# A change to a kernel

A Trainium2 kernel in raw Bass. Each change is traced through the code before it is run; then its result is given, and at the end why.

## The inputs

From the reference program:

~~~python
D_MODEL = 1024
BATCH = 1
SEQ = 512
DEPTH = 1
LRU_WIDTH = D_MODEL // 2
LRU_BLOCKS = 8
LRU_BLOCK = LRU_WIDTH // LRU_BLOCKS
CONV_WIDTH = 4
LRU_C = 8.0
NSA_HEADS = 8
HEAD_DIM = 64
NSA_WIDTH = NSA_HEADS * HEAD_DIM
NSA_KV_HEADS = 2
NSA_GROUP = NSA_HEADS // NSA_KV_HEADS
KV_WIDTH = NSA_KV_HEADS * HEAD_DIM
N_BRANCH = 3
CMP_STRIDE = 16
CMP_BLOCK = 2 * CMP_STRIDE
CMP_HIDDEN = 256
SEL_BLOCK = 64
SEL_TOPK = 16
WINDOW = 512
Q_BLOCK = 128
SEL_Q_CHUNK = 16
MIX_WIDTH = LRU_WIDTH + NSA_WIDTH
IN_SPLITS = (LRU_WIDTH, LRU_WIDTH, NSA_WIDTH, KV_WIDTH, KV_WIDTH, KV_WIDTH, KV_WIDTH, KV_WIDTH, KV_WIDTH, N_BRANCH * NSA_HEADS, NSA_WIDTH)
IN_WIDTH = sum(IN_SPLITS)
ATTN_SCALE = HEAD_DIM ** -0.5
NEG_INF = -1e30
FORCE = 1e6
EPS = 1e-6
kernel_name = 'hymba_rglru_nsa_alibi_adaln_block'
~~~

The reference program's inputs, by name, type and shape:

~~~text
x: float32 [1, 512, 1024]
c: float32 [1, 1024]
w_ada: float32 [1, 1024, 3072]
b_ada: float32 [1, 3072]
norm_g: float32 [1, 1024]
w_in: float32 [1, 1024, 2840]
conv_w: float32 [1, 4, 512]
conv_b: float32 [1, 512]
w_rg_a: float32 [1, 8, 64, 64]
b_rg_a: float32 [1, 512]
w_rg_x: float32 [1, 8, 64, 64]
b_rg_x: float32 [1, 512]
lru_lambda: float32 [1, 512]
cmp_pos_k: float32 [1, 32, 64]
cmp_w1_k: float32 [1, 2048, 256]
cmp_w2_k: float32 [1, 256, 64]
cmp_pos_v: float32 [1, 32, 64]
cmp_w1_v: float32 [1, 2048, 256]
cmp_w2_v: float32 [1, 256, 64]
g_q: float32 [1, 64]
g_k_cmp: float32 [1, 64]
g_k_slc: float32 [1, 64]
g_k_win: float32 [1, 64]
g_out_lru: float32 [1, 512]
g_out_nsa: float32 [1, 512]
w_out: float32 [1, 1024, 1024]
~~~

## The kernel

This version passes the check below. Parts that the changes do not touch are left out, as marked.

~~~python
import concourse.bass as bass
from concourse import mybir
ALU = mybir.AluOpType
ACT = mybir.ActivationFunctionType
AX = mybir.AxisListType
F32 = mybir.dt.float32
F32R = mybir.dt.float32r
I32 = mybir.dt.int32
P = 128
S = 512
D = 1024
T = S // P
KC = D // P
LRU = 512
CT = LRU // P
H = 8
KV = 2
G = H // KV
HD = 64
TAPS = 4
LRU_C = 8.0
CW = 32
NCMP = 31
MASKED = -1e30
EPS = 1e-6
SCALE = HD ** -0.5
SLOPES = [2.0 ** (-8.0 * (h + 1) / H) for h in range(H)]
UNITS = T * 2 * H
GELU_A, GELU_B = 0.7978845608028654, 0.044715
MAGIC = float(0x5F3759DF)
C_XLRU, C_ZLRU, C_Q, C_KCMP, C_KSLC, C_VSLC, C_KWIN, C_VWIN, C_GATE, C_ZNSA = 0, 512, 1024, 1536, 1792, 1920, 2048, 2176, 2304, 2328
NG = 24
R_CW, R_CB, R_BA, R_BX, R_LAM, R_GL, R_GN, ROWS = 0, 4, 5, 6, 7, 8, 9, 10
Q_GQ, Q_GS, Q_GW, Q_GC, Q_POSK, Q_POSV, QROWS = 0, 1, 2, 3, 4, 20, 36
PIECES = ([("in", C_XLRU, 512, k) for k in (0, 4)] + [("in", C_KCMP, 256, 0)]
          + [("in", c, 512, k) for c in (C_KSLC, C_Q, C_ZNSA, C_ZLRU) for k in (0, 4)]
          + [("out", 512 * half, 512, ct) for ct in (0, 4) for half in (0, 1)])
NP = len(PIECES)
PX, PC, PKV, PQ, PZN, PZL, PO = 0, 2, 3, 5, 7, 9, 11
RAW, HL = 3, 2
ITEMS = ([("ada", k) for k in range(KC)]
         + [("w", p) for p in range(4)] + [("gate", 0), ("w", 4), ("gate", 1), ("w", 5), ("gate", 2), ("w", 6), ("gate", 3)]
         + [("w", p) for p in range(7, NP)])
ITEM_OF = {it: n for n, it in enumerate(ITEMS)}
def build(nc, x, c, w_ada, b_ada, norm_g, w_in, conv_w, conv_b, w_rg_a, b_rg_a, w_rg_x, b_rg_x, lru_lambda,
# ... lines 46 to 52 left out
    def region(size):
        at = top[0]
        top[0] = at + (size + 31) // 32 * 32
        return at
    def sb(name, shape, at, dt=F32):
        return nc.alloc_sbuf_tensor_at(name, shape, dt, offset=at)
# ... lines 59 to 73 left out
    lru_x = sb("lru_x", [P, CT, S + 3], r_x1)
    lru_h = sb("lru_h", [P, CT, S], r_x1 + 8256)
    z_silu = sb("z_silu", [P, T, S], r_x2 + 8192)
    xT = sb("xT", [P, KC, S], r_x2)
    lru_c = sb("lru_c", [P, CT, S], r_x2)
    lru_d = sb("lru_d", [P, CT, S], r_x2 + 8192)
    yl_hi = sb("yl_hi", [P, CT, S], r_x2, F32R)
    yl_lo = sb("yl_lo", [P, CT, S], r_x1 + 8256, F32R)
# ... lines 82 to 112 left out
    gl_r = sb("gl_r", [P, 2 * CW], r_cs + 1280)
    v_blk = sb("v_blk", [P, KV, G * HD], r_vb)
    g_bc = sb("g_bc", [P, D], r_gb)
    def small(name, shape, dt=F32):
        n = 1
        for d in shape[1:]:
            n *= d
        return sb(name, shape, region(4 * n), dt)
    early = [r_v]
    def start_small(name, shape):
        at, n = early[0], 1
        for d in shape[1:]:
            n *= d
        early[0] = at + (4 * n + 31) // 32 * 32
        return sb(name, shape, at)
# ... lines 128 to 148 left out
    ps = nc.alloc_psum_tensor("ps", [P, 8, 512], F32)
    names = {}
    def sem(name):
        names[name] = nc.alloc_semaphore(name)
        return names[name]
    rows_in, c_in, small_in, w24_in, bd_in, w2_in, bg_in, w1_in, xres_in, stored = [sem(n) for n in (
        "rows_in", "c_in", "small_in", "w24_in", "bd_in", "w2_in", "bg_in", "w1_in", "xres_in", "stored")]
    x_in = [sem(f"x_in{t}") for t in range(T)]
    raw_in = [sem(f"raw_in{n}") for n in range(RAW)]
    (pool_setup, dve_setup, c_tanh, c_ready, cols_done, cols_ready, ssx_ready, rsx_ready, xn_ready, xt_psum, xt_ready,
     ada_used, ada_mm, ada_sum, shift_acc, hi_first, gacc_ready, s1_ready, h_full, h_hi_ready, h_ready, hi_done, lo_first, lo_done, piece_done, tile_done, z_done, gate_used) = [sem(n) for n in (
        "pool_setup", "dve_setup", "c_tanh", "c_ready", "cols_done", "cols_ready", "ssx_ready", "rsx_ready", "xn_ready", "xt_psum",
        "xt_ready", "ada_used", "ada_mm", "ada_sum", "shift_acc", "hi_first", "gacc_ready", "s1_ready", "h_full", "h_hi_ready", "h_ready", "hi_done", "lo_first", "lo_done", "piece_done",
        "tile_done", "z_done", "gate_used")]
    (w24_hi_ready, w24_ready, g24_done, g24_tanh, g24_turned, gates_ready, lam_exp, lam_ready, lru_x_ready, xc_ready, rg_mm,
     rg_tanh, ix_ready, a_ready, one_less_a2, sqrt_ready, lru_in, lru_h_ready, lru_sq, lru_sum, lru_ss, ssl_ready, rsl_ready,
     zl_tanh, yl_full, yl_hi_ready, yl_ready) = [sem(n) for n in (
        "w24_hi_ready", "w24_ready", "g24_done", "g24_tanh", "g24_turned", "gates_ready", "lam_exp", "lam_ready", "lru_x_ready",
        "xc_ready", "rg_mm", "rg_tanh", "ix_ready", "a_ready", "one_less_a2", "sqrt_ready", "lru_in", "lru_h_ready", "lru_sq",
        "lru_sum", "lru_ss", "ssl_ready", "rsl_ready", "zl_tanh", "yl_full", "yl_hi_ready", "yl_ready")]
    (cx_ready, hid_mm, gl_sq, gl_poly, gl_tanh, gl_ready, cw2_mm, kc_sq, kc_ss, kc_full, kc_hi, kc_ready, vc_ready,
     kv_sq, k_sum, q_sum, kn_ready, v_hi, v_ready, kt_mm, k_hi, k_lo, k_ready, q_sq, qn_ready, gate_mm, gate_bc) = [sem(n) for n in (
        "cx_ready", "hid_mm", "gl_sq", "gl_poly", "gl_tanh", "gl_ready", "cw2_mm", "kc_sq", "kc_ss", "kc_full", "kc_hi",
        "kc_ready", "vc_ready", "kv_sq", "k_sum", "q_sum", "kn_ready", "v_hi", "v_ready", "kt_mm", "k_hi", "k_lo", "k_ready", "q_sq",
        "qn_ready", "gate_mm", "gate_bc")]
    (bias_d, bias_h, bias_s, bias_ready, bias_m_ready, qt_mm, q_hi, q_st_ready, cs_mm, cs_sub, cs_biased, cp_ready, ct_mm, cpt_ready, cpv_mm, o_init,
     scores_done, biased, probs, pt_done, pt_hi_done, pt_lo_done, pv_done, o_scaled, o_added,
     zn_tanh, zn_ready, n_sq, y_ready, yt_mm, yn_hi_done, yn_ready, out_mm, out_gated, out_added, part_mm, part_ready, res_added,
     pchain, dchain, achain) = [sem(n) for n in (
        "bias_d", "bias_h", "bias_s", "bias_ready", "bias_m_ready", "qt_mm", "q_hi", "q_st_ready", "cs_mm", "cs_sub", "cs_biased", "cp_ready", "ct_mm",
        "cpt_ready", "cpv_mm", "o_init", "scores_done", "biased", "probs", "pt_done", "pt_hi_done", "pt_lo_done",
        "pv_done", "o_scaled", "o_added", "zn_tanh", "zn_ready", "n_sq", "y_ready", "yt_mm", "yn_hi_done",
        "yn_ready", "out_mm", "out_gated", "out_added", "part_mm", "part_ready", "res_added", "pchain", "dchain", "achain")]
    def bank(b):
        return ps[:, b, :]
    def tile_wait(eng, p0, t):
        if t == T - 1:
            eng.wait_ge(piece_done, p0 + 2)
        else:
            eng.wait_ge(tile_done, 3 * (PX, PKV, PQ).index(p0) + t + 1)
    def z_wait(eng, g):
        if g % T == T - 1:
            eng.wait_ge(piece_done, PZN + 2 * (g // T + 1))
        else:
            eng.wait_ge(z_done, (T - 1) * (g // T) + g % T + 1)
    def score_bank(u):
        return bank((4, 2)[u % 2])
    def turned_bank(u):
        return bank((5, 3)[u % 2])
    def item_wait(eng, it):
        n = ITEM_OF[it]
        eng.wait_ge(raw_in[n % RAW], 16 * (n // RAW + 1))
    def raw_of(it):
        return raw[ITEM_OF[it] % RAW]
    def piece_cols(p):
        return PIECES[p][2]
    def wv(t, p):
        return t[:].rearrange("p (k n) -> p k n", n=piece_cols(p))
    def row_loads(sp):
        sp.dma_start(rows_a[R_CW:R_CW + TAPS, :], conv_w[0]).then_inc(rows_in, 16)
        for r, v in ((R_CB, conv_b), (R_BA, b_rg_a), (R_BX, b_rg_x), (R_LAM, lru_lambda), (R_GL, g_out_lru), (R_GN, g_out_nsa)):
            sp.dma_start(rows_a[r:r + 1, :], v).then_inc(rows_in, 16)
        for r, v in ((Q_GQ, g_q), (Q_GS, g_k_slc), (Q_GW, g_k_win), (Q_GC, g_k_cmp)):
            sp.dma_start(rows_b[r:r + 1, :].rearrange("o (e d) -> o e d", e=2),
                         v.unsqueeze(1).broadcast_to([1, 2, HD])).then_inc(rows_in, 16)
        for r, v in ((Q_POSK, cmp_pos_k), (Q_POSV, cmp_pos_v)):
            sp.dma_start(rows_b[r:r + 16, :], v[0].rearrange("(j e) d -> j (e d)", e=2)).then_inc(rows_in, 16)
    def small_loads(sp):
        sp.dma_start(w24[:], w_in.rearrange("(p k) n -> p k n", k=KC)[:, :, C_GATE:C_GATE + NG]).then_inc(w24_in, 16)
        for rep in range(2):
            sp.dma_start(w2k[:, :, rep * HD:rep * HD + HD], w2_dram[0].rearrange("(k p) n -> p k n", p=P)).then_inc(w2_in, 16)
        sp.dma_start(w2v[:], w2_dram[1].rearrange("(k p) n -> p k n", p=P)).then_inc(w2_in, 16)
        sp.wait_ge(pool_setup, 2)
        for m, w in enumerate((w_rg_a, w_rg_x)):
            for e in range(2):
                sp.dma_start(bd[e * HD:e * HD + HD, m, :, e * HD:e * HD + HD],
                              w[0].rearrange("(t e) i j -> e i t j", e=2)[e]).then_inc(bd_in, 16)
# ... lines 226 to 270 left out
    def pool_program(g):
        gp = nc.gpsimd
        gp.memset(ident[:], 0.0).then_inc(pchain, 1)
        g.wait_ge(pchain, 1)
        gp.affine_select(out=ident[:], in_=ident[:], compare_op=ALU.not_equal, fill=1.0, base=0,
                         pattern=[[-1, P]], channel_multiplier=1).then_inc(pool_setup, 1)
        gp.memset(bd[:], 0.0).then_inc(pool_setup, 1)
        gp.memset(valid[:], 1.0).then_inc(pchain, 1)
        g.wait_ge(pchain, 2)
        gp.affine_select(out=valid[:], in_=valid[:], compare_op=ALU.is_ge, fill=0.0, base=-31,
                         pattern=[[0, 1]], channel_multiplier=1).then_inc(pool_setup, 1)
        def lo(p):
            g.wait_ge(hi_done, p + 1)
            item_wait(g, ("w", p))
            gp.tensor_tensor(w_lo[p % HL][:], raw_of(("w", p))[:], w_hi[p % HL][:].bitcast(F32),
                             ALU.subtract).then_inc(lo_done, 1)
        g.wait_ge(lam_ready, 1)
        gp.memset(gacc[:], 0.0).then_inc(gacc_ready, 1)
        g.wait_ge(hi_first, 1)
        item_wait(g, ("w", 0))
        gp.tensor_tensor(w_lo[0][:, 0:1024], raw_of(("w", 0))[:, 0:1024], w_hi[0][:, 0:1024].bitcast(F32),
                         ALU.subtract).then_inc(lo_first, 1)
        g.wait_ge(hi_done, 1)
        gp.tensor_tensor(w_lo[0][:, 1024:2048], raw_of(("w", 0))[:, 1024:2048], w_hi[0][:, 1024:2048].bitcast(F32),
                         ALU.subtract).then_inc(lo_done, 1)
        lo(1)
        g.wait_ge(w24_hi_ready, 1)
        gp.tensor_tensor(w24_lo[:], w24[:], w24_hi[:].bitcast(F32), ALU.subtract).then_inc(w24_ready, 1)
        for p in range(2, PQ + 3):
            lo(p)
        g.wait_ge(hid_mm, 2)
        gp.iota(bias[:, 0, :], pattern=[[1, S]], base=-(S - P), channel_multiplier=-1,
                allow_small_or_imprecise_dtypes=True).then_inc(bias_d, 1)
        gp.iota(bias_c[:, 0, :], pattern=[[16, CW]], base=31, channel_multiplier=-1,
                allow_small_or_imprecise_dtypes=True).then_inc(bias_d, 1)
        lo(8)
        g.wait_ge(bias_s, 2)
        gp.affine_select(out=bias[:, :, S - P:S], in_=bias[:, :, S - P:S], compare_op=ALU.is_ge, fill=MASKED, base=0,
                         pattern=[[0, H], [-1, P]], channel_multiplier=1).then_inc(bias_ready, 1)
        def mask_cmp(i):
            if i >= 1:
                g.wait_ge(cs_biased, i)
            gp.affine_select(out=bias_m[:], in_=bias_c[:], compare_op=ALU.is_ge, fill=MASKED, base=i * P - 31,
                             pattern=[[0, H], [-16, CW]], channel_multiplier=1).then_inc(bias_m_ready, 1)
        mask_cmp(0)
        def o_add(grp):
            i, b, kv = grp // 4, grp % 4 // 2, grp % 2
            g.wait_ge(o_scaled, grp + 1)
            o = qn[:, i, kv * 256:kv * 256 + 256].rearrange("p (g d) -> p g d", g=G)
            if grp % 4 == 0:
                g.wait_ge(o_init, i + 1)
            n = pool_n[0]
            gp.tensor_tensor(o, o, xo[grp % 2][:, :, 0:HD], ALU.add).then_inc(pchain, 1)
            pool_n[0] += 1
            g.wait_ge(pchain, pool_n[0])
            gp.tensor_tensor(o, o, xo[grp % 2][:, :, HD:P], ALU.add).then_inc(o_added, 1)
            g.wait_ge(o_added, grp + 1)
        g.wait_ge(lru_sq, 1)
        gp.tensor_tensor(lru_c[:, 0:2, :], lru_c[:, 0:2, :], lru_c[:, 2:4, :], ALU.add).then_inc(lru_sum, 1)
        g.wait_ge(lru_sum, 1)
        gp.tensor_tensor(lru_c[:, 0, :], lru_c[:, 0, :], lru_c[:, 1, :], ALU.add).then_inc(lru_sum, 1)
        pool_n = [2]
        for grp in range(4 * T):
            if grp in LO_AT:
                lo(LO_AT[grp])
            if grp % 4 == 0 and grp // 4 + 1 < T:
                mask_cmp(grp // 4 + 1)
            o_add(grp)
        g.wait_ge(xres_in, 16)
        g.wait_ge(part_ready, 2 * T)
        for half, t in OUT_ORDER:
            n = half * T + t
            gp.tensor_tensor(part[:, n, :], part[:, n, :], x_res[:, t, half * 512:half * 512 + 512], ALU.add).then_inc(res_added, 1)
    def act_program(act):
        sc = nc.scalar
        act.dma_start(c_col[:], c[0].rearrange("(p k) -> p k", k=KC)).then_inc(c_in, 16)
        act.dma_start(b_mod[:], b_ada[0, 0:2048].rearrange("(s p k) -> p s k", s=2, k=KC)).then_inc(small_in, 16)
        act.dma_start(ng_col[:], norm_g[0].rearrange("(p k) -> p k", k=KC)).then_inc(small_in, 16)
        def hi(p):
            item_wait(act, ("w", p))
            if p - HL >= PO:
                act.wait_ge(part_mm, T * (p - HL - PO + 1))
            elif p >= HL:
                act.wait_ge(piece_done, p - HL + 1)
            sc.activation(w_hi[p % HL][:], raw_of(("w", p))[:], ACT.Copy).then_inc(hi_done, 1)
        act.wait_ge(c_in, 16)
        sc.activation(c_t[:], c_col[:], ACT.Tanh, scale=0.5).then_inc(c_tanh, 1)
        for t in range(T):
            act.wait_ge(x_in[t], 16)
            if t >= 1:
                act.wait_ge(ssx_ready, t)
            sc.activation(junk[:], xn[:, t, :], ACT.Square, accum_out=ss_x[:, t:t + 1]).then_inc(ssx_ready, 1)
        act.wait_ge(rsx_ready, 1)
        for t in range(T):
# ... lines 365 to 383 left out
        for ct in range(CT):
# ... lines 385 to 390 left out
        def gelu_act(w):
            hid = bank((6, 2)[w])[:, 0:4 * CW].rearrange("p (m n) -> p m n", m=2)
            act.wait_ge(hid_mm, w + 1)
            sc.activation(gl_q[:, :, 0:2 * NCMP], hid[:, :, 0:2 * NCMP], ACT.Square).then_inc(gl_sq, 1)
            act.wait_ge(gl_poly, w + 1)
            sc.activation(gl_q[:, :, 0:2 * NCMP], gl_q[:, :, 0:2 * NCMP], ACT.Tanh, scale=GELU_A).then_inc(gl_tanh, 1)
        gelu_act(0)
        hi(5)
        act.wait_ge(cw2_mm, 1)
        sc.activation(gl_t[:, 0:2 * NCMP], bank(6)[:, 0:2 * NCMP], ACT.Square, scale=0.5).then_inc(kc_sq, 1)
        act.wait_ge(kc_full, 1)
        sc.activation(kc_st[:, :, 0, 0:NCMP], gl_t[:, 0:2 * NCMP].rearrange("p (k n) -> p k n", k=KV), ACT.Copy).then_inc(kc_hi, 1)
        act.wait_ge(g24_turned, 1)
        for t in range(T):
            tile_wait(act, PKV, t)
            row = bank(t).rearrange("p (b s n) -> p b s n", b=2, s=2)
            if t >= 2:
                act.wait_ge(k_sum, t - 1)
            sc.activation(sq[t % 2][:, 0:256].rearrange("p (b n) -> p b n", b=2), row[:, :, 0, :], ACT.Square).then_inc(kv_sq, 1)
            for b in range(2):
                sc.activation(v_hl[:, b, :, t, 0:HD], row[:, b, 1, :].rearrange("p (k d) -> p k d", k=KV), ACT.Copy).then_inc(v_hi, 1)
        hi(6)
        for ct in range(CT):
            for m in range(2):
                act.wait_ge(rg_mm, 2 * ct + m + 1)
                dst = (lru_c, lru_d)[m]
                sc.activation(dst[:, ct, :], bank(ct % 2 * 2 + m), ACT.Tanh, scale=0.5, bias=hb[:, m, ct:ct + 1]).then_inc(rg_tanh, 1)
        for b in range(2):
            act.wait_ge(kt_mm, b + 1)
            for kv in range(KV):
                a = kv * HD
                sc.activation(k_st[a:a + HD, b, kv, 0, :], ps[a:a + HD, b, :], ACT.Identity,
                              scale=gk[a:a + HD, b:b + 1]).then_inc(k_hi, 1)
        hi(7)
        act.wait_ge(ix_ready, 1)
        act.wait_ge(rg_tanh, 2 * CT)
        for ct in range(CT):
            sc.activation(lru_d[:, ct, :], lru_c[:, ct, :], ACT.Exp, scale=n4sp[:, ct:ct + 1], bias=n4sp[:, ct:ct + 1]).then_inc(a_ready, 1)
            sc.activation(lru_x[:, ct, 0:S], lru_c[:, ct, :], ACT.Tanh, scale=p4sp[:, ct:ct + 1], bias=p4sp[:, ct:ct + 1]).then_inc(a_ready, 1)
            act.wait_ge(a_ready, 3 * ct + 2)
            sc.activation(lru_c[:, ct, :], lru_d[:, ct, :], ACT.Square).then_inc(a_ready, 1)
        gelu_act(1)
        for t in range(T):
            if t == 1:
                act.wait_ge(one_less_a2, 1)
                sc.activation(lru_c[:], lru_c[:], ACT.Sqrt, scale=0.25).then_inc(sqrt_ready, 1)
            tile_wait(act, PQ, t)
            if t >= 2:
                act.wait_ge(q_sum, t - 1)
            sc.activation(sq[t % 2][:], bank(4 + t), ACT.Square).then_inc(q_sq, 1)
        for half in range(2):
            act.wait_ge(gate_mm, half + 1)
            sc.activation(g_bc[:, half * 512:half * 512 + 512], bank(2 - half), ACT.Copy).then_inc(gate_bc, 1)
        hi(8)
        def q_hi_part(i):
            act.wait_ge(qt_mm, i + 1)
            if i >= 2:
                act.wait_ge(scores_done, 2 * H * (i - 1))
                act.wait_ge(cs_mm, i - 1)
            src = bank(6).rearrange("p (a n) -> p a n", a=H // 2)
            for e in range(2):
                sc.activation(q_st[i % 2][e * HD:e * HD + HD, e:H:2, :], src[e * HD:e * HD + HD], ACT.Copy).then_inc(q_hi, 1)
        def cmp_exp(i):
            act.wait_ge(cs_sub, i + 1)
            sc.activation(c_s[:], c_s[:], ACT.Exp).then_inc(cp_ready, 1)
        def cmp_pt(i):
            act.wait_ge(ct_mm, i + 1)
            sc.activation(c_pt[:], bank(6)[:, 0:256].rearrange("p (k n) -> p k n", k=KV), ACT.Copy).then_inc(cpt_ready, 1)
        def prob(u):
            act.wait_ge(biased, u + 1)
            n = (u // (2 * H) + 1) * P
            sc.activation(sc_sb[u % 3][:, 0:n], sc_sb[u % 3][:, 0:n], ACT.Exp, scale=-1.0, bias=negmax[:, u:u + 1],
                          accum_out=den[:, u:u + 1]).then_inc(probs, 1)
        def pt_hi_part(u):
            act.wait_ge(pt_done, u + 1)
            if u >= 2:
                act.wait_ge(pv_done, u - 1)
            n = (u // (2 * H) + 1) * P
            sc.activation(pt_hi[u % 2][:, 0:n], turned_bank(u)[:, 0:n], ACT.Copy).then_inc(pt_hi_done, 1)
        q_hi_part(0)
        act.wait_ge(lru_h_ready, CT)
        sc.activation(lru_c[:], lru_h[:], ACT.Square).then_inc(lru_sq, 1)
        cmp_exp(0)
        def z_lru(ct):
            z_wait(act, T + ct)
            act.wait_ge(one_less_a2, 1)
            if ct >= 2:
                act.wait_ge(yl_full, ct - 1)
            sc.activation(lru_x[:, 1 + ct % 2, 0:S], bank(ct % 2), ACT.Tanh, scale=0.5).then_inc(zl_tanh, 1)
        def yl_hi_part(ct):
            act.wait_ge(yl_full, ct + 1)
            act.wait_ge(lru_ss, 1)
            sc.activation(yl_hi[:, ct, :], lru_h[:, ct, :], ACT.Copy).then_inc(yl_hi_ready, 1)
        def z_nsa(t):
            z_wait(act, t)
            act.wait_ge(lru_h_ready, CT)
            sc.activation(z_silu[:, t, :], bank(t % 2), ACT.Tanh, scale=0.5).then_inc(zn_tanh, 1)
        def o_squares(t):
            act.wait_ge(o_added, 4 * (t + 1))
            if t >= 1:
                act.wait_ge(n_sq, t)
            sc.activation(pt_sq[:], qn[:, t, :], ACT.Square, accum_out=ss_n[:, t:t + 1]).then_inc(n_sq, 1)
        def yn_hi_part(t):
            act.wait_ge(yt_mm, t + 1)
            for ct in range(CT):
                sc.activation(yn_hi[:, ct, t * P:(t + 1) * P], bank(6)[:, ct * P:(ct + 1) * P], ACT.Identity,
                              scale=gn_half[:, ct:ct + 1]).then_inc(yn_hi_done, 1)
        for u in range(UNITS + 2):
            i, r = u // (2 * H), u % (2 * H)
            if u >= 2:
                pt_hi_part(u - 2)
            if u < UNITS:
                prob(u)
            if u in HI_AT:
                hi(HI_AT[u])
            if u == 2:
                cmp_pt(0)
            if i + 1 < T and u < UNITS:
                if r == 7:
                    q_hi_part(i + 1)
                if r == 11:
                    cmp_exp(i + 1)
                if r == 13:
                    cmp_pt(i + 1)
            if u in ZN_AT:
                z_nsa(ZN_AT.index(u))
            if u in ZL_AT:
                z_lru(ZL_AT.index(u))
            if u - 2 in ZL_AT:
                yl_hi_part(ZL_AT.index(u - 2))
            if u in SQ_AT:
                o_squares(SQ_AT.index(u))
            if u - 2 in Y_AT:
                yn_hi_part(Y_AT.index(u - 2))
        yn_hi_part(T - 1)
        o_squares(T - 1)
    def dve_program(dve):
        v = nc.vector
        n_link = [0]
        def link(ins):
            n_link[0] += 1
            ins.then_inc(dchain, 1)
            dve.wait_ge(dchain, n_link[0])
        def rsqrt(dst, src, tmp):
            link(v.tensor_scalar(tmp.bitcast(I32), src.bitcast(I32), 1, None, ALU.logical_shift_right))
            link(v.tensor_scalar(dst.bitcast(I32), tmp.bitcast(I32), -1.0, MAGIC, ALU.mult, ALU.add))
            for _ in range(3):
                link(v.tensor_tensor(tmp, dst, dst, ALU.mult))
                link(v.scalar_tensor_tensor(out=tmp, in0=tmp, scalar=-0.5, in1=src, op0=ALU.mult, op1=ALU.mult))
                link(v.scalar_tensor_tensor(out=dst, in0=tmp, scalar=1.5, in1=dst, op0=ALU.add, op1=ALU.mult))
# ... lines 541 to 544 left out
        link(v.scalar_tensor_tensor(out=c_silu[:], in0=c_t[:], scalar=1.0, in1=c_col[:], op0=ALU.add, op1=ALU.mult))
# ... lines 546 to 587 left out
        def h_lo_part(k):
            dve.wait_ge(h_hi_ready, k + 1)
            v.tensor_tensor(h_lo[:, k, :], h_f[:, k, :], h_hi[:, k, :].bitcast(F32), ALU.subtract).then_inc(h_ready, 1)
# ... lines 591 to 603 left out
        link(v.scalar_tensor_tensor(out=sp[:], in0=sp[:], scalar=1.0, in1=lam_s[:], op0=ALU.add, op1=ALU.mult))
        link(v.tensor_scalar(lam_2[:], lam, -1.0, 0.0, ALU.mult, ALU.max))
        link(v.scalar_tensor_tensor(out=sp[:], in0=sp[:], scalar=2.0, in1=lam_2[:], op0=ALU.mult, op1=ALU.add))
# ... lines 607 to 636 left out
        for ct in range(CT):
            dve.wait_ge(lru_x_ready, ct + 1)
            if ct == 0:
                dve.wait_ge(dchain, n_link[0])
            link(v.tensor_scalar(lru_h[:, ct, :], lru_x[:, ct, 0:S], cols_a[:, ct, R_CW:R_CW + 1],
                                 cols_a[:, ct, R_CB:R_CB + 1], ALU.mult, ALU.add))
            for i in range(1, TAPS):
                ins = v.scalar_tensor_tensor(out=lru_h[:, ct, :], in0=lru_x[:, ct, i:i + S],
                                             scalar=cols_a[:, ct, R_CW + i:R_CW + i + 1], in1=lru_h[:, ct, :],
                                             op0=ALU.mult, op1=ALU.add)
                if i == TAPS - 1:
# ... lines 648 to 650 left out
        def cmp_stack(w):
            dve.wait_ge(piece_done, PC + 1)
            for kv in range(KV):
                for par in range(2):
                    for var in range(2):
                        src = ps[kv * HD:kv * HD + HD, 4 + w, :].rearrange("p (c j e) -> p e j c", j=8, e=2)[:, par]
                        q0 = (Q_POSK, Q_POSV)[w] + 8 * var
                        pos = cols_b[par * HD:par * HD + HD, q0:q0 + 8].unsqueeze(2).broadcast_to([HD, 8, CW])
                        ins = v.tensor_tensor(cmp_x[w][par * HD:par * HD + HD, var, :, kv, :], src, pos, ALU.add)
                        ins.then_inc(cx_ready, 1)
# ... lines 661 to 719 left out
        dve.wait_ge(rg_tanh, 2 * CT)
        v.scalar_tensor_tensor(out=lru_h[:], in0=lru_d[:], scalar=1.0, in1=lru_h[:], op0=ALU.add, op1=ALU.mult).then_inc(ix_ready, 1)
        for b in range(2):
            for kv in range(KV):
                a = kv * HD
                dve.wait_ge(k_hi, 2 * b + kv + 1)
                v.scalar_tensor_tensor(out=k_st[a:a + HD, b, kv, 1, :], in0=ps[a:a + HD, b, :], scalar=gk[a:a + HD, b:b + 1],
                                       in1=k_st[a:a + HD, b, kv, 0, :].bitcast(F32), op0=ALU.mult, op1=ALU.subtract).then_inc(k_lo, 1)
        dve.wait_ge(bias_d, 2)
        for h in range(H - 1, 0, -1):
            v.tensor_scalar(bias[:, h, :], bias[:, 0, :], SLOPES[h], None, ALU.mult).then_inc(bias_h, 1)
            v.tensor_scalar(bias_c[:, h, :], bias_c[:, 0, :], SLOPES[h], None, ALU.mult).then_inc(bias_h, 1)
        v.tensor_scalar(bias[:, 0, :], bias[:, 0, :], SLOPES[0], None, ALU.mult).then_inc(bias_s, 1)
        v.tensor_scalar(bias_c[:, 0, :], bias_c[:, 0, :], SLOPES[0], None, ALU.mult).then_inc(bias_s, 1)
        gelu_dve(1)
        dve.wait_ge(a_ready, 3 * CT)
        v.scalar_tensor_tensor(out=lru_c[:], in0=lru_c[:], scalar=1.0, in1=lru_x[:, :, 0:S], op0=ALU.add, op1=ALU.mult).then_inc(one_less_a2, 1)
        for t in range(T):
            dve.wait_ge(q_sq, t + 1)
            v.tensor_reduce(ss_q[:, t, :], sq[t % 2][:].rearrange("p (n d) -> p n d", d=HD), AX.X, ALU.add).then_inc(q_sum, 1)
            if t == 0:
                dve.wait_ge(sqrt_ready, 1)
                v.tensor_tensor(lru_c[:], lru_c[:], lru_h[:], ALU.mult).then_inc(lru_in, 1)
        dve.wait_ge(q_sum, T)
        link(v.tensor_scalar(ss_q[:], ss_q[:], 1.0 / HD, EPS, ALU.mult, ALU.add))
        rsqrt(rs_q[:].rearrange("p t n -> p (t n)"), ss_q[:].rearrange("p t n -> p (t n)"), nt1[:, 0:H * T])
        for t in range(T):
            v.tensor_tensor(qn[:, t, :].rearrange("p (n d) -> p n d", d=HD), bank(4 + t).rearrange("p (n d) -> p n d", d=HD),
                            rs_q[:, t, :].unsqueeze(2).broadcast_to([P, H, HD]), ALU.mult).then_inc(qn_ready, 1)
        dve.wait_ge(lru_in, 1)
        for ct in range(CT):
            v.tensor_tensor_scan(lru_h[:, ct, :], lru_d[:, ct, :], lru_c[:, ct, :], 0.0, ALU.mult, ALU.add).then_inc(lru_h_ready, 1)
        def value_blocks():
            dve.wait_ge(qn_ready, T)
            link(v.memset(v_blk[:], 0.0))
            dve.wait_ge(cw2_mm, 2)
            for kv in range(KV):
                for g in range(G):
                    v.tensor_scalar(v_blk[g * CW:(g + 1) * CW, kv, g * HD:(g + 1) * HD],
                                    ps[g * CW:(g + 1) * CW, 3, kv * HD:(kv + 1) * HD], 0.5, None, ALU.mult).then_inc(vc_ready, 1)
        def q_lo_part(i):
            src = bank(6).rearrange("p (a n) -> p a n", a=H // 2)
            for e in range(2):
                dve.wait_ge(q_hi, 2 * i + e + 1)
                o = 1 - e
                v.tensor_tensor(q_st[i % 2][o * HD:o * HD + HD, e:H:2, :], src[e * HD:e * HD + HD],
                                q_st[i % 2][e * HD:e * HD + HD, e:H:2, :].bitcast(F32), ALU.subtract).then_inc(q_st_ready, 1)
        def cmp_soft(i):
            dve.wait_ge(cs_mm, i + 1)
            if i >= 1:
                dve.wait_ge(ct_mm, i)
            dve.wait_ge(bias_m_ready, i + 1)
            src = bank(6).rearrange("p (h s n) -> p h s n", h=H, s=2)
            link(v.tensor_tensor(c_s[:], src[:, :, 1, :], bias_m[:], ALU.add))
            v.tensor_tensor(c_s[:], src[:, :, 0, :], c_s[:], ALU.add).then_inc(cs_biased, 1)
            dve.wait_ge(cs_biased, i + 1)
            link(v.tensor_reduce(c_max[:], c_s[:], AX.X, ALU.max))
            v.tensor_tensor(c_s[:], c_s[:], c_max[:].unsqueeze(2).broadcast_to([P, H, CW]), ALU.subtract).then_inc(cs_sub, 1)
        def cmp_factor(i):
            dve.wait_ge(cp_ready, i + 1)
            link(v.tensor_reduce(c_den[:], c_s[:], AX.X, ALU.add))
            link(v.reciprocal(c_den[:], c_den[:]))
            link(v.tensor_tensor(c_f[:], c_den[:], gates[:, i, 0:H], ALU.mult))
            if i == 0:
                link(v.tensor_scalar(c_f[:], c_f[:], valid[:, 0:1], None, ALU.mult))
        def cmp_out(i):
            dve.wait_ge(cpv_mm, i + 1)
            v.tensor_tensor(qn[:, i, :].rearrange("p (n d) -> p n d", d=HD), bank(6).rearrange("p (n d) -> p n d", d=HD),
                            c_f[:].unsqueeze(2).broadcast_to([P, H, HD]), ALU.mult).then_inc(o_init, 1)
        def add_bias(u):
            i, h = u // (2 * H), u % H
            n = (i + 1) * P
            dve.wait_ge(scores_done, u + 1)
            if u >= 3:
                dve.wait_ge(pt_done, u - 2)
            v.tensor_tensor_reduce(out=sc_sb[u % 3][:, 0:n], in0=score_bank(u)[:, 0:n], in1=bias[:, h, S - n:S], scale=-1.0,
                                   scalar=3e38, op0=ALU.add, op1=ALU.min, accum_out=negmax[:, u:u + 1]).then_inc(biased, 1)
        def pt_lo_part(u):
            n = (u // (2 * H) + 1) * P
            dve.wait_ge(pt_hi_done, u + 1)
            if u >= 2:
                dve.wait_ge(pv_done, u - 1)
            v.tensor_tensor(pt_lo[u % 2][:, 0:n], turned_bank(u)[:, 0:n], pt_hi[u % 2][:, 0:n].bitcast(F32),
                            ALU.subtract).then_inc(pt_lo_done, 1)
        def out_factor(grp):
            i, b, kv = grp // 4, grp % 4 // 2, grp % 2
            dve.wait_ge(probs, 4 * grp + 4)
            f = f_u[:, grp % 4, :]
            link(v.reciprocal(f, den[:, 4 * grp:4 * grp + 4]))
            link(v.tensor_tensor(f, f, gates[:, i, (1 + b) * H + kv * G:(1 + b) * H + kv * G + G], ALU.mult))
        def scale_out(grp):
            dve.wait_ge(pv_done, 4 * grp + 4)
            if grp >= 2:
                dve.wait_ge(o_added, grp - 1)
            v.tensor_tensor(xo[grp % 2][:], bank(7).rearrange("p (g n) -> p g n", g=G),
                            f_u[:, grp % 4, :].unsqueeze(2).broadcast_to([P, G, P]), ALU.mult).then_inc(o_scaled, 1)
        dve.wait_ge(gates_ready, 1)
        q_lo_part(0)
        value_blocks()
        dve.wait_ge(bias_ready, 1)
        cmp_soft(0)
        def z_lru(ct):
            dve.wait_ge(zl_tanh, ct + 1)
            dve.wait_ge(lru_sq, 1)
            tz = lru_x[:, 1 + ct % 2, 0:S]
            link(v.scalar_tensor_tensor(out=tz, in0=tz, scalar=1.0, in1=bank(ct % 2), op0=ALU.add, op1=ALU.mult))
            v.scalar_tensor_tensor(out=lru_h[:, ct, :], in0=tz, scalar=gl_half[:, ct:ct + 1], in1=lru_h[:, ct, :],
                                   op0=ALU.mult, op1=ALU.mult).then_inc(yl_full, 1)
        def yl_lo_dve(ct):
            dve.wait_ge(yl_hi_ready, ct + 1)
            v.tensor_tensor(yl_lo[:, ct, :], lru_h[:, ct, :], yl_hi[:, ct, :].bitcast(F32), ALU.subtract).then_inc(yl_ready, 1)
        def z_nsa(t):
            dve.wait_ge(zn_tanh, t + 1)
            v.scalar_tensor_tensor(out=z_silu[:, t, :], in0=z_silu[:, t, :], scalar=1.0, in1=bank(t % 2), op0=ALU.add,
                                   op1=ALU.mult).then_inc(zn_ready, 1)
        def part_out(n):
            half, t = n // T, n % T
            dve.wait_ge(part_mm, n + 1)
            dve.wait_ge(gate_bc, 2)
            v.scalar_tensor_tensor(out=part[:, n, :], in0=bank(n % 2), scalar=rs_l[:, t:t + 1],
                                   in1=g_bc[:, half * 512:half * 512 + 512], op0=ALU.mult, op1=ALU.mult).then_inc(part_ready, 1)
        def y_rows(t):
            dve.wait_ge(o_added, 4 * (t + 1))
            dve.wait_ge(zn_ready, t + 1)
            v.tensor_tensor(z_silu[:, t, :], qn[:, t, :], z_silu[:, t, :], ALU.mult).then_inc(y_ready, 1)
        def rms_n(t0, t1):
            dve.wait_ge(n_sq, t1)
            link(v.tensor_scalar(ss_n[:, t0:t1], ss_n[:, t0:t1], 1.0 / S, EPS, ALU.mult, ALU.add))
            rsqrt(rs_n[:, t0:t1], ss_n[:, t0:t1], nt1[:, 0:t1 - t0])
# ... lines 849 to 858 left out
            dve.wait_ge(out_gated, n + 1)
            dve.wait_ge(res_added, n + 1)
            o = part[:, half * T + t, :]
            v.tensor_tensor(o, o, tail[n % 2][:], ALU.add).then_inc(out_added, 1)
        def yn_lo_part(t):
            dve.wait_ge(yn_hi_done, CT * (t + 1))
            for ct in range(CT):
                v.scalar_tensor_tensor(out=yn_lo[:, ct, t * P:(t + 1) * P], in0=bank(6)[:, ct * P:(ct + 1) * P],
                                       scalar=gn_half[:, ct:ct + 1], in1=yn_hi[:, ct, t * P:(t + 1) * P].bitcast(F32),
                                       op0=ALU.mult, op1=ALU.subtract).then_inc(yn_ready, 1)
        for u in range(UNITS + 4):
            i, r = u // (2 * H), u % (2 * H)
            if u < UNITS:
                add_bias(u)
            if 3 <= u < UNITS + 3:
                pt_lo_part(u - 3)
            if u >= 6 and (u - 6) % 4 == 0:
                out_factor((u - 6) // 4)
            if u >= 7 and (u - 7) % 4 == 0:
                scale_out((u - 7) // 4)
            if u == 5:
                dve.wait_ge(lru_ss, 1)
                v.tensor_scalar(ss_l[:], bank(6)[:, 0:T], 1.0 / LRU, EPS, ALU.mult, ALU.add).then_inc(ssl_ready, 1)
            if u == RSL_AT:
                dve.wait_ge(ssl_ready, 1)
                rsqrt(rs_l[:], ss_l[:], nt1[:, 0:T])
            if u == 0:
                cmp_factor(0)
            if u == 3:
                cmp_out(0)
            if i + 1 < T and u < UNITS:
                if r == 8:
                    q_lo_part(i + 1)
                if r == 10:
                    cmp_soft(i + 1)
                if r == 12:
                    cmp_factor(i + 1)
                if r == 15:
                    cmp_out(i + 1)
            if u - 1 in ZN_AT:
                z_nsa(ZN_AT.index(u - 1))
            if u - 1 in ZL_AT:
                z_lru(ZL_AT.index(u - 1))
            if u - 3 in ZL_AT:
                yl_lo_dve(ZL_AT.index(u - 3))
            if u in PART_AT:
                part_out(PART_AT.index(u))
            if u in Y_AT:
                y_rows(Y_AT.index(u))
# ... lines 908 to 918 left out
    def pe_program(pe):
# ... lines 920 to 923 left out
        for ct in range(CT):
# ... lines 925 to 943 left out
        def piece_in(p):
            pe.wait_ge(lo_done, p + 1)
# ... lines 946 to 998 left out
        def kv_steps(a, b):
            for j in range(a, b):
                if j == 0:
                    pe.wait_ge(lru_x_ready, CT)
                group_step(PKV, j, (0, 1, 2, 3), False)
        def cmp_hidden(w, b):
            pe.wait_ge(w1_in, 16 * (w + 1))
            pe.wait_ge(cx_ready, 8 * (w + 1))
            for m in range(2):
                for j in range(16):
                    var, j8 = j // 8, j % 8
                    last = mm(bank(b)[:, m * 2 * CW:m * 2 * CW + 2 * NCMP], w1[:, j, m * P:(m + 1) * P],
                              cmp_x[w][:, var, j8, :, var:var + NCMP], start=(j == 0), stop=(j == 15))
            last.then_inc(hid_mm, 1)
# ... lines 1013 to 1033 left out
        for ct in range(CT):
            for m in range(2):
                if ct >= 2:
                    pe.wait_ge(rg_tanh, 2 * (ct - 2) + m + 1)
                mm(bank(ct % 2 * 2 + m), bd[:, m, ct, :], lru_h[:, ct, :], start=True, stop=True).then_inc(rg_mm, 1)
        for b in range(2):
            pe.wait_ge(rg_tanh, 2 * (CT - 2) + b + 1)
# ... lines 1041 to 1048 left out
        def value_weights():
            pe.wait_ge(gl_ready, 2)
            for g in range(G):
                for kv in range(KV):
                    for m in range(2):
                        last = mm(ps[g * CW:(g + 1) * CW, 3, kv * HD:(kv + 1) * HD], gl_g[:, m, kv * CW:(kv + 1) * CW],
                                  w2v[:, m, :], start=(m == 0), stop=(m == 1))
            last.then_inc(cw2_mm, 1)
        def lru_squares():
            pe.wait_ge(lru_sum, 2)
            pe.wait_ge(o_init, 1)
            for t in range(T):
                last = mm(bank(6)[:, t:t + 1], lru_c[:, 0, t * P:(t + 1) * P], ones[:, 0:1], start=True, stop=True)
            last.then_inc(lru_ss, 1)
        def q_turn(i):
            pe.wait_ge(qn_ready, 3)
            if i >= 1:
                pe.wait_ge(o_init, i)
            if i == 1:
                pe.wait_ge(ssl_ready, 1)
            for a in range(H // 2):
                last = tr(bank(6)[:, a * P:(a + 1) * P], qn[:, i, a * P:(a + 1) * P], ident[:])
            last.then_inc(qt_mm, 1)
        def cmp_scores(i):
            pe.wait_ge(q_st_ready, 2 * (i + 1))
            pe.wait_ge(kc_ready, 1)
            for h in range(H):
                last = mm(bank(6)[:, h * 2 * CW:(h + 1) * 2 * CW], q_st[i % 2][:, h, :],
                          kc_st[:, h // G].rearrange("p s n -> p (s n)"), start=True, stop=True)
            last.then_inc(cs_mm, 1)
        def cmp_turn(i):
            pe.wait_ge(cp_ready, i + 1)
            for kv in range(KV):
                last = tr(bank(6)[:, kv * P:(kv + 1) * P], c_s[:, kv * G:(kv + 1) * G, :].rearrange("p g n -> p (g n)"), ident[:])
            last.then_inc(ct_mm, 1)
        def cmp_values(i):
            pe.wait_ge(cpt_ready, i + 1)
            pe.wait_ge(vc_ready, 2 * G)
            for kv in range(KV):
                last = mm(bank(6)[:, kv * 256:(kv + 1) * 256], c_pt[:, kv, :], v_blk[:, kv, :], start=True, stop=True)
            last.then_inc(cpv_mm, 1)
        def scores(u):
            i, b, h = u // (2 * H), u % (2 * H) // H, u % H
            n = (i + 1) * P
            if u == 0:
                pe.wait_ge(k_lo, 2 * KV)
                pe.wait_ge(k_ready, 16 * 2 * KV)
                pe.wait_ge(gate_bc, 2)
                pe.wait_ge(qn_ready, T)
            if u >= 2:
                pe.wait_ge(biased, u - 1)
            pe.wait_ge(q_st_ready, 2 * (i + 1))
            for part in range(2):
                last = mm(score_bank(u)[:, 0:n], q_st[i % 2][:, h, :], k_st[:, b, h // G, part, 0:n], start=(part == 0), stop=(part == 1))
            last.then_inc(scores_done, 1)
        def turn(u):
            pe.wait_ge(probs, u + 1)
            if u == 1:
                pe.wait_ge(vc_ready, 2 * G)
            if u >= 2:
                pe.wait_ge(pt_lo_done, u - 1)
            for kt in range(u // (2 * H) + 1):
                last = tr(turned_bank(u)[:, kt * P:(kt + 1) * P], sc_sb[u % 3][:, kt * P:(kt + 1) * P], ident[:])
            last.then_inc(pt_done, 1)
        def values(u):
            i, b, h = u // (2 * H), u % (2 * H) // H, u % H
            pe.wait_ge(pt_lo_done, u + 1)
            if u % 4 == 0 and u >= 4:
                pe.wait_ge(o_scaled, u // 4)
            for kt in range(i + 1):
                for n, part in enumerate((pt_lo, pt_hi)):
                    last = mm(bank(7)[:, h % G * P:(h % G + 1) * P], part[u % 2][:, kt * P:(kt + 1) * P],
                              v_hl[:, b, h // G, kt, :], start=(kt == 0 and n == 0), stop=(kt == i and n == 1))
            last.then_inc(pv_done, 1)
# ... lines 1123 to 1158 left out
        def y_turn(t):
            pe.wait_ge(y_ready, t + 1)
            if t >= 1:
                pe.wait_ge(yn_ready, CT * t)
            else:
                pe.wait_ge(o_init, T)
            for ct in range(CT):
                last = tr(bank(6)[:, ct * P:(ct + 1) * P], z_silu[:, t, ct * P:(ct + 1) * P], ident[:])
            last.then_inc(yt_mm, 1)
        def out_nsa(n, kk):
            half, t = OUT_ORDER[n]
            if kk == 0:
                if n < 2:
                    pe.wait_ge(part_ready, 2 * T - 1 + n)
                if n == 2 * T - 1:
                    pe.wait_ge(out_gated, 1)
                pe.wait_ge(yn_ready, CT * (t + 1))
                piece_in(PO + 2 + half)
            ins = triple(PO + 2 + half, kk, OUT_BANKS[n], kk, (yn_hi[:, kk, :], yn_lo[:, kk, :]), t, kk == 0, kk == CT - 1, False)
            if kk == CT - 1:
                ins.then_inc(out_mm, 1)
        def attention_step(u):
            i, r = u // (2 * H), u % (2 * H)
            if u < UNITS:
                scores(u)
            if u >= 4:
                values(u - 4)
            for j in FILL_OF.get(u, ()):
                if j < FILLS:
                    filler(j)
                else:
                    out_nsa((j - FILLS) // CT, (j - FILLS) % CT)
            if 2 <= u < UNITS + 2:
                turn(u - 2)
            if u == 0:
                cmp_turn(0)
            if u == 2:
                cmp_values(0)
            if u == 4:
                lru_squares()
            if u - 1 in Y_AT:
                y_turn(Y_AT.index(u - 1))
            if i + 1 < T and u < UNITS:
                if r == 6:
                    q_turn(i + 1)
                if r == 9:
                    cmp_scores(i + 1)
                if r == 12:
                    cmp_turn(i + 1)
                if r == 14:
                    cmp_values(i + 1)
        pe.wait_ge(gate_used, 4)
        pe.wait_ge(k_lo, 2 * KV)
        pe.wait_ge(gl_ready, 2)
        for half in range(2):
            mm(bank(2 - half), ones[:], gacc[:, half * 512:half * 512 + 512], start=True, stop=True).then_inc(gate_mm, 1)
        for j in range(4):
            filler(j)
        value_weights()
# ... lines 1218 to 1228 left out
            if n == 2:
                pe.wait_ge(biased, UNITS)
                pe.wait_ge(pt_lo_done, UNITS)
            if n == 4:
                y_turn(T - 1)
            if n == 6:
                pe.wait_ge(o_scaled, 4 * T)
            for kk in range(CT):
                out_nsa(n, kk)
    FILL0 = 16
    FILLS = 2 * T * (KC + CT)
    FILL_OF = {}
    for g, start in zip(range(2, 2 * T), (2, 8, 16, 22, 28, 34)):
        for k in range(KC):
            FILL_OF.setdefault(start + k * 3 // 4, []).append(g * KC + k)
    for n in range(2 * T):
        for kk in range(CT):
            FILL_OF.setdefault(45 + (4 * n + kk) // 2, []).append(2 * T * KC + n * CT + kk)
    for j in range(2 * CT):
        FILL_OF.setdefault(62 + j // 2, []).append(FILLS + j)
    ZN_AT, ZL_AT, PART_AT = [0, 1, 8, 14], [22, 28, 34, 40], [47 + 2 * n for n in range(2 * T)]
    HI_AT = {11: 9, 14: 10, 37: 11, 41: 12, 53: 13, 61: 14}
    LO_AT = {2: 9, 3: 10, 9: 11, 10: 12, 13: 13, 15: 14}
    RSL_AT = 45
    SQ_AT, Y_AT = [28, 44, 60], [49, 53, 60]
    OUT_ORDER = [(0, 0), (0, 1), (0, 2), (1, 0), (1, 1), (1, 2), (0, 3), (1, 3)]
    OUT_BANKS = [0, 1, 2, 3, 4, 5, 7, 0]
    tail = [sb(f"tail{n}", [P, S], r_sb + 2048 * n) for n in range(2)]
    pt_sq = sb("pt_sq", [P, S], r_x1)
    with nc.Block() as block:
        block.sync(sync_program)
        block.gpsimd(pool_program)
        block.scalar(act_program)
        block.vector(dve_program)
        block.tensor(pe_program)
_INS = ['x', 'c', 'w_ada', 'b_ada', 'norm_g', 'w_in', 'conv_w', 'conv_b', 'w_rg_a', 'b_rg_a', 'w_rg_x', 'b_rg_x',
        'lru_lambda', 'cmp_pos_k', 'cmp_w1_k', 'cmp_w2_k', 'cmp_pos_v', 'cmp_w1_v', 'cmp_w2_v', 'g_q', 'g_k_cmp',
        'g_k_slc', 'g_k_win', 'g_out_lru', 'g_out_nsa', 'w_out']
_OUTS = [((1, 512, 1024), 'float32')]
def kernel(**inputs):
    import numpy as _np
    import concourse.bacc as _bacc
    from concourse import mybir as _mybir
    from concourse.bass_utils import run_bass_kernel_spmd as _run
    nc = _bacc.Bacc("TRN2", target_bir_lowering=False, num_devices=1)
    arrays, args = {}, []
    for name in _INS:
        a = _np.ascontiguousarray(inputs[name])
        arrays[f"in_{name}_dram"] = a
        args.append(nc.dram_tensor(f"in_{name}_dram", a.shape, _mybir.dt.from_np(a.dtype), kind="ExternalInput").ap())
    for i, (shape, dtype) in enumerate(_OUTS):
        dt = _mybir.dt.from_np(_np.dtype(dtype))
        args.append(nc.dram_tensor(f"out_{i}_dram", shape, dt, kind="ExternalOutput").ap())
# ... lines 1282 to 1286 left out
~~~

## The check

Each version is built for the chip and then run in the instruction-level simulator with its race detector on. The run must end, and the outputs must be finite and agree with the reference within bounds. A version can fail by a data race, a semaphore race, a deadlock, NaN or inf, wrong values, a read of memory that it has not written, or a refusal by the build. The simulator fills memory that was never written with NaN and refuses most reads of bytes that still belong to an earlier tile. The race detector takes semaphore waits and drains, with what follows from them, as order. Queue order serves between TensorE's matmuls and transposes, except in the row-tile case below; on another engine it does not order a compute instruction's write after an earlier compute instruction's read, whatever the distance. It also counts as data races, when nothing orders them, two engines on one PSUM bank and 32-partition quadrant, reads included; two matmuls from different row tiles of one tiling mode into one bank and quadrant; and two Pool instructions in which different Q7 cores both read or both write the same 16 partitions, the cores being counted from each operand's start partition. A wait on an engine's compute instruction covers its earlier compute instructions. Most reads of SBUF or PSUM bytes last written under another tensor's name are refused, padding included.

## Change 1, to the kernel above

~~~diff
--- before.py
+++ after.py
@@ -171,11 +171,11 @@
         "cx_ready", "hid_mm", "gl_sq", "gl_poly", "gl_tanh", "gl_ready", "cw2_mm", "kc_sq", "kc_ss", "kc_full", "kc_hi",
         "kc_ready", "vc_ready", "kv_sq", "k_sum", "q_sum", "kn_ready", "v_hi", "v_ready", "kt_mm", "k_hi", "k_lo", "k_ready", "q_sq",
         "qn_ready", "gate_mm", "gate_bc")]
-    (bias_d, bias_h, bias_s, bias_ready, bias_m_ready, qt_mm, q_hi, q_st_ready, cs_mm, cs_sub, cs_biased, cp_ready, ct_mm, cpt_ready, cpv_mm, o_init,
+    (bias_d, bias_h, bias_s, bias_ready, bias_m_ready, vblk_clear, qt_mm, q_hi, q_st_ready, cs_mm, cs_sub, cs_biased, cp_ready, ct_mm, cpt_ready, cpv_mm, o_init,
      scores_done, biased, probs, pt_done, pt_hi_done, pt_lo_done, pv_done, o_scaled, o_added,
      zn_tanh, zn_ready, n_sq, y_ready, yt_mm, yn_hi_done, yn_ready, out_mm, out_gated, out_added, part_mm, part_ready, res_added,
      pchain, dchain, achain) = [sem(n) for n in (
-        "bias_d", "bias_h", "bias_s", "bias_ready", "bias_m_ready", "qt_mm", "q_hi", "q_st_ready", "cs_mm", "cs_sub", "cs_biased", "cp_ready", "ct_mm",
+        "bias_d", "bias_h", "bias_s", "bias_ready", "bias_m_ready", "vblk_clear", "qt_mm", "q_hi", "q_st_ready", "cs_mm", "cs_sub", "cs_biased", "cp_ready", "ct_mm",
         "cpt_ready", "cpv_mm", "o_init", "scores_done", "biased", "probs", "pt_done", "pt_hi_done", "pt_lo_done",
         "pv_done", "o_scaled", "o_added", "zn_tanh", "zn_ready", "n_sq", "y_ready", "yt_mm", "yn_hi_done",
         "yn_ready", "out_mm", "out_gated", "out_added", "part_mm", "part_ready", "res_added", "pchain", "dchain", "achain")]
@@ -325,6 +325,8 @@
             g.wait_ge(pchain, pool_n[0])
             gp.tensor_tensor(o, o, xo[grp % 2][:, :, HD:P], ALU.add).then_inc(o_added, 1)
             g.wait_ge(o_added, grp + 1)
+        g.wait_ge(qn_ready, T)
+        gp.memset(v_blk[:], 0.0).then_inc(vblk_clear, 1)
         g.wait_ge(lru_sq, 1)
         gp.tensor_tensor(lru_c[:, 0:2, :], lru_c[:, 0:2, :], lru_c[:, 2:4, :], ALU.add).then_inc(lru_sum, 1)
         g.wait_ge(lru_sum, 1)
@@ -431,7 +433,7 @@
             sc.activation(lru_c[:, ct, :], lru_d[:, ct, :], ACT.Square).then_inc(a_ready, 1)
         gelu_act(1)
         for t in range(T):
-            if t == 1:
+            if t == 3:
                 act.wait_ge(one_less_a2, 1)
                 sc.activation(lru_c[:], lru_c[:], ACT.Sqrt, scale=0.25).then_inc(sqrt_ready, 1)
             tile_wait(act, PQ, t)
@@ -468,9 +470,6 @@
             n = (u // (2 * H) + 1) * P
             sc.activation(pt_hi[u % 2][:, 0:n], turned_bank(u)[:, 0:n], ACT.Copy).then_inc(pt_hi_done, 1)
         q_hi_part(0)
-        act.wait_ge(lru_h_ready, CT)
-        sc.activation(lru_c[:], lru_h[:], ACT.Square).then_inc(lru_sq, 1)
-        cmp_exp(0)
         def z_lru(ct):
             z_wait(act, T + ct)
             act.wait_ge(one_less_a2, 1)
@@ -495,15 +494,20 @@
             for ct in range(CT):
                 sc.activation(yn_hi[:, ct, t * P:(t + 1) * P], bank(6)[:, ct * P:(ct + 1) * P], ACT.Identity,
                               scale=gn_half[:, ct:ct + 1]).then_inc(yn_hi_done, 1)
+        z_nsa(0)
+        cmp_exp(0)
         for u in range(UNITS + 2):
             i, r = u // (2 * H), u % (2 * H)
+            if u == LSQ_AT:
+                act.wait_ge(lru_h_ready, CT)
+                sc.activation(lru_c[:], lru_h[:], ACT.Square).then_inc(lru_sq, 1)
             if u >= 2:
                 pt_hi_part(u - 2)
             if u < UNITS:
                 prob(u)
             if u in HI_AT:
                 hi(HI_AT[u])
-            if u == 2:
+            if u == 1:
                 cmp_pt(0)
             if i + 1 < T and u < UNITS:
                 if r == 7:
@@ -737,21 +741,20 @@
         for t in range(T):
             dve.wait_ge(q_sq, t + 1)
             v.tensor_reduce(ss_q[:, t, :], sq[t % 2][:].rearrange("p (n d) -> p n d", d=HD), AX.X, ALU.add).then_inc(q_sum, 1)
-            if t == 0:
-                dve.wait_ge(sqrt_ready, 1)
-                v.tensor_tensor(lru_c[:], lru_c[:], lru_h[:], ALU.mult).then_inc(lru_in, 1)
         dve.wait_ge(q_sum, T)
         link(v.tensor_scalar(ss_q[:], ss_q[:], 1.0 / HD, EPS, ALU.mult, ALU.add))
         rsqrt(rs_q[:].rearrange("p t n -> p (t n)"), ss_q[:].rearrange("p t n -> p (t n)"), nt1[:, 0:H * T])
         for t in range(T):
             v.tensor_tensor(qn[:, t, :].rearrange("p (n d) -> p n d", d=HD), bank(4 + t).rearrange("p (n d) -> p n d", d=HD),
                             rs_q[:, t, :].unsqueeze(2).broadcast_to([P, H, HD]), ALU.mult).then_inc(qn_ready, 1)
-        dve.wait_ge(lru_in, 1)
-        for ct in range(CT):
-            v.tensor_tensor_scan(lru_h[:, ct, :], lru_d[:, ct, :], lru_c[:, ct, :], 0.0, ALU.mult, ALU.add).then_inc(lru_h_ready, 1)
+        dve.wait_ge(sqrt_ready, 1)
+        v.tensor_tensor(lru_c[:], lru_c[:], lru_h[:], ALU.mult).then_inc(lru_in, 1)
+        def recurrence():
+            dve.wait_ge(lru_in, 1)
+            for ct in range(CT):
+                v.tensor_tensor_scan(lru_h[:, ct, :], lru_d[:, ct, :], lru_c[:, ct, :], 0.0, ALU.mult, ALU.add).then_inc(lru_h_ready, 1)
         def value_blocks():
-            dve.wait_ge(qn_ready, T)
-            link(v.memset(v_blk[:], 0.0))
+            dve.wait_ge(vblk_clear, 1)
             dve.wait_ge(cw2_mm, 2)
             for kv in range(KV):
                 for g in range(G):
@@ -815,9 +818,10 @@
                             f_u[:, grp % 4, :].unsqueeze(2).broadcast_to([P, G, P]), ALU.mult).then_inc(o_scaled, 1)
         dve.wait_ge(gates_ready, 1)
         q_lo_part(0)
-        value_blocks()
+        recurrence()
         dve.wait_ge(bias_ready, 1)
         cmp_soft(0)
+        value_blocks()
         def z_lru(ct):
             dve.wait_ge(zl_tanh, ct + 1)
             dve.wait_ge(lru_sq, 1)
@@ -876,7 +880,7 @@
                 out_factor((u - 6) // 4)
             if u >= 7 and (u - 7) % 4 == 0:
                 scale_out((u - 7) // 4)
-            if u == 5:
+            if u == LSS_AT + 1:
                 dve.wait_ge(lru_ss, 1)
                 v.tensor_scalar(ss_l[:], bank(6)[:, 0:T], 1.0 / LRU, EPS, ALU.mult, ALU.add).then_inc(ssl_ready, 1)
             if u == RSL_AT:
@@ -1194,7 +1198,7 @@
                 cmp_turn(0)
             if u == 2:
                 cmp_values(0)
-            if u == 4:
+            if u == LSS_AT:
                 lru_squares()
             if u - 1 in Y_AT:
                 y_turn(Y_AT.index(u - 1))
@@ -1246,10 +1250,10 @@
             FILL_OF.setdefault(45 + (4 * n + kk) // 2, []).append(2 * T * KC + n * CT + kk)
     for j in range(2 * CT):
         FILL_OF.setdefault(62 + j // 2, []).append(FILLS + j)
-    ZN_AT, ZL_AT, PART_AT = [0, 1, 8, 14], [22, 28, 34, 40], [47 + 2 * n for n in range(2 * T)]
+    ZN_AT, ZL_AT, PART_AT = [-1, 0, 8, 14], [22, 28, 34, 40], [47 + 2 * n for n in range(2 * T)]
     HI_AT = {11: 9, 14: 10, 37: 11, 41: 12, 53: 13, 61: 14}
     LO_AT = {2: 9, 3: 10, 9: 11, 10: 12, 13: 13, 15: 14}
-    RSL_AT = 45
+    RSL_AT, LSQ_AT, LSS_AT = 45, 1, 5
     SQ_AT, Y_AT = [28, 44, 60], [49, 53, 60]
     OUT_ORDER = [(0, 0), (0, 1), (0, 2), (1, 0), (1, 1), (1, 2), (0, 3), (1, 3)]
     OUT_BANKS = [0, 1, 2, 3, 4, 5, 7, 0]
~~~

### Trace

1. The hunks, in order.
   - Semaphore tuple: adds `vblk_clear`, at the same position in both lists.
   - Pool: adds `g.wait_ge(qn_ready, T)` and a memset of `v_blk` that increments `vblk_clear`, before the `lru_sq` wait.
   - ACT: the Sqrt over `lru_c` moves from t == 1 to t == 3.
   - ACT: the Square of `lru_h` into `lru_c` leaves the prelude and is issued at u == LSQ_AT = 1. `z_nsa(0)` now precedes `cmp_exp(0)`. `cmp_pt(0)` moves from u == 2 to u == 1.
   - DVE: the `lru_c * lru_h` multiply moves after the qn products, and the scans become `recurrence()`. The `v_blk` memset goes, replaced by a wait on `vblk_clear`.
   - DVE: the order becomes q_lo_part, recurrence, cmp_soft, value_blocks.
   - DVE and PE: the `ss_l` read moves to u == 6 and `lru_squares` to u == 5, both on bank 6.
   - Constants: `ZN_AT` starts with -1, 0. `LSQ_AT` and `LSS_AT` are new.

2. Names. Both lists insert `vblk_clear` after `bias_m_ready`, so unpacking keeps every pair aligned. The printed lists hold under 200 semaphores, against the 256 on the core, of which some are reserved. `LSQ_AT` and `LSS_AT` are assigned before the Block calls the programs, so the closures find them.

3. Pool memset. `v_blk` is SBUF F32, 2*256*4 = 2048 bytes, a legal Pool target. Pool waits `qn_ready` 4. DVE reaches that after `q_sq` 4 and its own `q_sum` 4, with no dependence on Pool beyond `bias_d` and earlier work. Pool then increments `vblk_clear` to 1. DVE waits `vblk_clear` 1 and `cw2_mm` 2 before its eight writes, each `.then_inc(vc_ready, 1)`. `cmp_values(0)` waits `vc_ready` 2*G = 8. Clear, fill and read are therefore in one chain.

4. Does an earlier tenant of `r_vb` still have a reader? The old memset came after `q_lo_part(0)`, which had waited `q_hi`, hence `qt_mm` 1. The new one has `qn_ready` 4 instead, which reaches PE through `q_sq` 4 and so through the q pieces. On PE the difference is the work between those pieces and q_turn(0): the gate matmuls on `gacc`, fillers, and `value_weights` on `gl_g`. The offsets of these tensors are left out, so an alias cannot be tested. Nothing printed puts `gacc` or `gl_g` in `r_vb`; `gl_r` is in `r_cs`. This stays the least visible place.

5. Sqrt. DVE issues `one_less_a2` before its t loop, so ACT at t = 3 waits on something already issued. ACT at t = 2 needs `q_sum` 1 and at t = 3 `q_sum` 2. DVE's reduce no longer waits on `sqrt_ready` inside the loop, so its t = 0 and t = 1 reduces run freely. No cycle appears. The multiply then waits `sqrt_ready` 1, which covers the Sqrt write. Through ACT's `one_less_a2` wait it also covers DVE's earlier `lru_h` write.

6. Recurrence. It waits `lru_in` 1, then four scans read `lru_d` and `lru_c` and write `lru_h`, taking `lru_h_ready` to 4. It sits behind `q_lo_part(0)`, which needs `q_hi` 2. ACT issues `q_hi_part(0)` before `z_nsa(0)`, the first ACT instruction that now waits `lru_h_ready` 4. No cycle.

7. `z_nsa(0)` ahead of `cmp_exp(0)`. It writes `z_silu[:, 0, :]`, bytes of `lru_d`. Its wait `lru_h_ready` 4 follows the last scan, so that overwrite is ordered. It also needs `z_done` 1, the end of filler group 0. `FILL0 = 16`, and `FILL_OF` starts with group 2, so groups 0 and 1 belong before the loop. The prelude lines are partly left out. Could those fillers wait on `cmp_exp(0)`? Its consumer `cmp_turn(0)` is issued at PE u == 0, after the prelude. Pieces 7 and 8 need hi(8), before `q_hi_part(0)` on ACT, and lo(8), before `bias_ready` on Pool. This closes on the printed lines.

8. `ZN_AT`. ACT runs `z_nsa(0)` explicitly, then u = 0 gives index 1, u = 8 index 2, u = 14 index 3. DVE tests u - 1: u = 0 finds -1 and runs index 0, u = 1 runs index 1, then u = 9 and u = 15. Each tile is done once. At DVE u = 0, `add_bias(0)` needs only `scores_done` 1, `cmp_factor(0)` needs `cp_ready` 1 from before ACT's loop, and `zn_tanh` 1 is also earlier. At ACT u = 0, `z_nsa(1)` needs `z_done` 2, from prelude group 1. Group 2 on bank 0 starts at PE u = 2, after DVE's u = 0 release in program terms; the filler's own wait is left out, but release comes no later than before.

9. `cmp_soft(0)` before `value_blocks()`. If `c_s` overlays GELU scratch, is `value_weights` finished? `cmp_soft` waits `cs_mm` 1. The call of `cmp_scores(0)` is not printed; `attention_step` only calls i + 1, so it belongs to the PE prelude. `value_weights()` is printed ahead of the omitted lines, and a wait on an engine's compute instruction covers its earlier compute instructions. `cs_mm` 1 thus covers the `gl_g` reads if the call lies there. Bank 3 stays untouched meanwhile: `turn(1)` waits `vc_ready` 8, scores(0) uses bank 4 and scores(1) bank 2.

10. Bank 6 with the earlier `cmp_pt(0)`. The order is `cs_sub` 1, `cp_ready` 1, `cmp_turn(0)` giving `ct_mm` 1, ACT's copy giving `cpt_ready` 1, `cmp_values(0)` at PE u = 2, and `cmp_out(0)` at DVE u = 3 giving `o_init` 1. ACT at u = 1 first needs `biased` 2, which needs scores(1); PE issues that after `cmp_turn(0)`, with no `biased` wait below u = 2. No cycle.

11. LRU squares. ACT at u = 1 waits `lru_h_ready` 4 and writes `lru_c`, whose last readers were the scans. Pool waits `lru_sq`, makes two sums and reaches `lru_sum` 2. PE at u = 5 waits `lru_sum` 2 and `o_init` 1, then writes bank 6 and increments `lru_ss`. At u = 6 PE issues scores(6), values(2), turn(4), then `q_turn(1)`, which waits `ssl_ready` 1. DVE u = 6 needs `scores_done` 7, `pt_done` 4 and `pt_hi_done` 4, all issued before that wait, so `ssl_ready` arrives. `q_turn(1)` therefore overwrites bank 6 after the read. ACT takes `q_hi_part(1)` at u = 7, later.

12. Later users. DVE `z_lru(0)` at u = 23 waits `lru_sq` 1 before changing `lru_h`. `yl_hi_part` waits `lru_ss` 1 before overwriting `lru_c`. Pool's `mask_cmp(1)` follows the sums but needs only `cs_biased` 1, and DVE wants `bias_m_ready` 2 only at u = 10.

13. Removed link. `link` counts dynamically, so dropping the memset leaves `dchain` consistent. Neither reader nor writer on DVE now needs that link for data: recurrence waits `lru_in`, and value_blocks waits `vblk_clear`.

14. Weighing. No printed line shows a fault. The riskiest new access is the Pool memset of `v_blk`, ordered by `qn_ready` T before it and `vblk_clear` after it. The remaining doubt is an unseen overlay of `r_vb` or a filler wait, either of which would show as a race or a stall. The forecast is a pass.

Verdict before the run: it passes the check (chance of passing: 82 in 100).

### Result

The version passed the check.

## Why change 1 passed

A near version deadlocked:

~~~text
DeadlockException: Deadlock detected!
simulate(): machine quiescent with 13 timeline(s) still parked — deadlock:
  Core 0: PE waits for DVE, DVE waits for PE.
  Core 0: PE is stuck at I-3082 (Matmult, kernel.py:1074): ssl_ready (Sem166) is 0 and must be >= 1. DVE I-1588 (TensorScalarPtr, kernel.py:885) would add 1, but comes 6 instructions after I-1580, where DVE is stuck.
  Core 0: DVE is stuck at I-1580 (EventSemaphore, just before kernel.py:798): scores_done (Sem216) is 7 and must be >= 8. PE I-3089 (Matmult, kernel.py:1106) would add 1, but comes 6 instructions after I-3082, where PE is stuck; 56 more instructions would add to it.
[cut]
~~~

From that version to this one:

~~~diff
--- before.py
+++ after.py
@@ -1254,5 +1254,5 @@
     HI_AT = {11: 9, 14: 10, 37: 11, 41: 12, 53: 13, 61: 14}
     LO_AT = {2: 9, 3: 10, 9: 11, 10: 12, 13: 13, 15: 14}
-    RSL_AT, LSQ_AT, LSS_AT = 45, 2, 6
+    RSL_AT, LSQ_AT, LSS_AT = 45, 1, 5
     SQ_AT, Y_AT = [28, 44, 60], [49, 53, 60]
     OUT_ORDER = [(0, 0), (0, 1), (0, 2), (1, 0), (1, 1), (1, 2), (0, 3), (1, 3)]
~~~

The place nearest to breaking is the handshake on bank 6. On PE, `q_turn(1)` at u == 6 waits `ssl_ready` 1. On DVE, that increment sits behind `if u == LSS_AT + 1:`.

With `LSS_AT` = 5, DVE reaches it at u == 6. Ahead of it stand `add_bias(6)` (`scores_done` 7, `pt_done` 4), `pt_lo_part(3)` (`pt_hi_done` 4, `pv_done` 2), `out_factor(0)` (`probs` 4) and the wait on `lru_ss` 1. PE issues scores(6) at the head of its u == 6 step, and turn(3) and values(1) at u == 5, all before `q_turn(1)`.

With `LSS_AT` = 6, the increment comes at DVE u == 7, behind `add_bias(7)`, which waits `scores_done` 8. scores(7) comes after `q_turn(1)` on PE. The near version's message names that pair: PE held at `ssl_ready` 0, DVE at `scores_done` 7 of 8. The two versions differ only in the constants line. It also moves `LSQ_AT` from 2 to 1, which the message does not involve.

The deciding rule comes from the code and is confirmed by the message: an increment must not stand behind a wait that only later work of the waiting engine can meet.

On a chip. No chip run of this version is shown, and a pass in the simulator leaves that open.

The trace in hindsight. Step 11 decided it, with `scores_done` 7 issued before `q_turn(1)`; it left out `pv_done` 2 and `probs` 4, both also available. Step 10 is false in "ACT at u = 1 first needs `biased` 2": the first wait there is `lru_h_ready` 4, already met by `z_nsa(0)`, then `biased` 2. Step 2 holds: the printed lists give 141 semaphores, and the near run's Sem166 and Sem216 fit numbering from 100, so a last one of 240. Steps 4, 7, 8 and 9 rested partly on left-out offsets, prelude lines and filler waits. The pass settles for the simulator the doubts about a `r_vb` overlay, the `c_s` scratch and the prelude fillers.

To carry over. When a step constant moves work between two engines' unrolled loops, list every wait that stands before the increment in the same iteration, and check that the matching increments, whichever engine makes them, can all come before the waiting engine passes its own wait; one iteration later may close a cycle.
